# A change to a kernel

A Trainium2 kernel in raw Bass for eight cores. Each change is traced through the code before it is run; then its result is given, and at the end why.

## The inputs

From the reference program:

~~~python
D_MODEL = 1024
BATCH = 4
SEQ = 4096
DEPTH = 1
CHUNK = 64
N_META = 16
Q_BLOCK = 128
D_CONV = 512
CONV_WIDTH = 31
N_HEADS = 8
QK_NOPE = 64
QK_ROPE = 32
V_HEAD = 64
D_ATTN = N_HEADS * V_HEAD
Q_LORA = 384
KV_LORA = 256
ROPE_THETA = 10000.0
D_MIX = D_CONV + D_ATTN
D_IN = 2 * D_CONV + Q_LORA + KV_LORA + QK_ROPE
D_FF = 2816
FFN_CONV_WIDTH = 3
EPS = 1e-6
NEG = -1e30
def setup_inputs(seed: int = 0) -> dict:
    key = jax.random.key(seed)
    ks = jax.random.split(key, 24)
    f32 = jnp.float32
    def nrm(k, shape, scale):
        return jax.random.normal(k, shape, f32) * scale
    def gain(k, shape):
        return 1.0 + 0.02 * jax.random.normal(k, shape, f32)
    L = DEPTH
    return {
        'x': jax.random.normal(ks[0], (BATCH, SEQ, D_MODEL), f32),
        'meta_tokens': nrm(ks[1], (N_META, D_MODEL), 1.0),
        'mix_norm_g': gain(ks[2], (L, D_MODEL)),
        'w_in': nrm(ks[3], (L, D_MODEL, D_IN), D_MODEL ** -0.5),
        'q_norm_g': gain(ks[4], (L, Q_LORA)),
        'w_uq': nrm(ks[5], (L, Q_LORA, N_HEADS * (QK_NOPE + QK_ROPE)), Q_LORA ** -0.5),
        'kv_norm_g': gain(ks[6], (L, KV_LORA)),
        'w_ukv': nrm(ks[7], (L, KV_LORA, N_HEADS * (QK_NOPE + V_HEAD)), KV_LORA ** -0.5),
        'conv_w': nrm(ks[8], (L, CONV_WIDTH, D_CONV), CONV_WIDTH ** -0.5),
        'conv_b': nrm(ks[9], (L, D_CONV), 0.02),
        'conv_ln_g': gain(ks[10], (L, D_CONV)),
        'conv_ln_b': nrm(ks[11], (L, D_CONV), 0.02),
        'conv_out_g': gain(ks[12], (L, D_CONV)),
        'attn_out_g': gain(ks[13], (L, D_ATTN)),
        'w_out': nrm(ks[14], (L, D_MIX, D_MODEL), D_MIX ** -0.5),
        'ffn_norm_g': gain(ks[15], (L, D_MODEL)),
        'w_ffn_up': nrm(ks[16], (L, D_MODEL, 2 * D_FF), D_MODEL ** -0.5),
        'ffn_conv_w': nrm(ks[17], (L, FFN_CONV_WIDTH, 2 * D_FF), FFN_CONV_WIDTH ** -0.5),
        'ffn_conv_b': nrm(ks[18], (L, 2 * D_FF), 0.02),
        'w_ffn_down': nrm(ks[19], (L, D_FF, D_MODEL), D_FF ** -0.5),
        'final_norm_g': gain(ks[20], (D_MODEL,)),
    }
~~~

## The kernel

This version passes the check below. Parts that the changes do not touch are left out, as marked.

~~~python
import numpy as np
import ml_dtypes
from contextlib import ExitStack
import concourse.bass as bass
import concourse.mybir as mybir
from concourse.bass_utils import run_bass_kernel_spmd
F32 = mybir.dt.float32
BF = mybir.dt.bfloat16
AF = mybir.ActivationFunctionType
ALU = mybir.AluOpType
D = 1024
NWIN = 2080
HALO = 32
# ... lines 14 to 19 stand in the diff
SCALE = 96 ** -0.5
NEGM = -30000.0
UPAD = 30
V_GOUT = 0
V_CW = 8
V_CB = V_CW + 124
V_LG = V_CB + 4
V_LB = V_LG + 4
# ... lines 28 to 34 stand in the diff
        self.lo = lo
        self.hi = hi
        self.n = 0
# ... lines 38 to 43 left out
    def up(self, name, shape, dt=F32):
        sz = self._size(shape, dt)
        off = self.lo
        self.lo += sz
        assert self.lo <= self.hi, ("SBUF overflow", name, self.lo, self.hi)
        self.n += 1
        return self.nc.alloc_sbuf_tensor_at("%s_%d" % (name, self.n), list(shape), dt, offset=off)
# ... lines 51 to 56 left out
def blocks_of(n, bs=128):
    return [(r, min(bs, n - r)) for r in range(0, n, bs)]
def build():
    nc = bass.Bass("TRN2", target_bir_lowering=False)
    es = ExitStack()
    def dram(name, shape, dt=F32, out=False):
        return nc.dram_tensor(name, list(shape), dt, kind="ExternalOutput" if out else "ExternalInput")
    xw_d = dram("xw", [NWIN, D])
# ... lines 65 to 70 left out
    maskq_d = dram("maskq", [9, NWIN], BF)
    ident_d = dram("ident", [128, 128], BF)
    vecs_d = dram("vecs", [128, NV])
    gin_d = dram("gin", [128, D])
    gq_d = dram("gq", [128, 384])
    gkv_d = dram("gkv", [128, 256])
    gffn_d = dram("gffn", [128, D])
    gfin_d = dram("gfin", [128, D])
    win_d = dram("win", [128, 8, 1696])
    wuq_d = dram("wuq", [128, 3, 768])
    wk_d = dram("wk", [128, 2, 512])
    wv_d = dram("wv", [128, 2, 512])
    wout_d = dram("wout", [128, 8, D])
# ... lines 84 to 101 stand in the diff
    ckvnT = A.up("ckvnT", [128, 2, NK], BF)
    krotT = A.up("krotT", [32, NK], BF)
    cqnT = A.up("cqnT", [128, 3, NWIN], BF)
# ... lines 105 to 107 left out
    mark_lat = A.lo
    diag = A.up("diag", [128, 4, 31, 128], BF)
    uT = A.up("uT", [128, 4, UPAD + NWIN], BF)
    mark1 = A.lo
    win = A.up("win", [128, 8, 1696], BF)
    gin = A.up("gin", [128, D])
# ... lines 114 to 118 left out
    junk = A.up("junk", [128, D], BF)
    junku = A.up("junku", [128, 384], BF)
    nbs = [A.up("nb%d" % i, [128, D], BF) for i in range(2)]
# ... lines 122 to 127 left out
    A.lo = mark1
    y_sb = A.up("y_sb", [128, 4, 512])
    ybf = A.up("ybf", [128, 4, 512], BF)
    ysq = A.up("ysq", [128, 4, 512], BF)
# ... lines 132 to 137 stand in the diff
    Vt = A.up("Vt", [128, 33, 8, 65], BF)
    KTs = [A.up("KT%d" % i, [128, NK], BF) for i in range(2)]
# ... lines 140 to 142 left out
    qbf = [A.up("qbf%d" % i, [128, 768], BF) for i in range(2)]
    csq3 = A.up("csq3", [128, 17, 128])
# ... lines 145 to 164 stand in the diff
    for g in range(4):
        for bi, (r0, nb) in enumerate(blocks_of(512)):
            B1.append((xp_d, g * 512 + r0, nb, r0, g, g * 512 + r0, None, g * 4 + bi, None))
    B1.append((meta_d, 0, NMETA, 0, 4, NPRE, None, 16, None))
    B1.append((xw_d, 0, HALO, 0, 5, None, 0, None, 0))
    for g in range(4):
        for bi, (r0, nb) in enumerate(blocks_of(512)):
            B1.append((xw_d, HALO + g * 512 + r0, nb, r0, 6 + g, KOWN + g * 512 + r0, HALO + g * 512 + r0,
# ... lines 173 to 191 left out
    GL = []
# ... lines 193 to 259 left out
        for (c0, n) in key_tiles:
# ... lines 261 to 285 left out
    for u, un in enumerate(U3):
# ... lines 287 to 293 left out
        if un[0] != "E":
            slot[u] = len(slot_user)
            slot_user.append(u)
# ... lines 297 to 302 left out
    s_ocp = sem("o_copied")
    s_orc = sem("o_reciprocal")
# ... lines 305 to 356 stand in the diff
        e.dma_start(gin[:], gin_d.ap()).then_inc(s_gains, 16)
        e.dma_start(gq[:], gq_d.ap()).then_inc(s_gains, 16)
# ... lines 359 to 361 left out
        for b, (src, row, nb, r0, g, kcol, wcol, ck, cq) in enumerate(B1):
            if b >= 3:
                e.wait_ge(s_nb, b - 2)
            e.dma_start(xts[b % 3][:nb], src.ap()[row:row + nb, :]).then_inc(s_x[b % 3], 16)
# ... lines 366 to 373 left out
        for n in range(16):
            if n >= 2:
                e.wait_ge(s_wout, n - 1)
            kc, hf = n // 2, n % 2
            e.dma_start(wstage[n % 2][:], wout_d.ap()[:, kc, hf * 512:(hf + 1) * 512]).then_inc(s_wst[n % 2], 16)
        for (s, v) in END3:
# ... lines 380 to 401 stand in the diff
            e.dma_start(wuq[:, kc, :], wuq_d.ap()[:, kc, :], max_dma_last_dim=8192).then_inc(s_w3, 16)
        for kc in range(2):
            e.dma_start(wk[:, kc, :], wk_d.ap()[:, kc, :], max_dma_last_dim=8192).then_inc(s_w3, 16)
            e.dma_start(wv[:, kc, :], wv_d.ap()[:, kc, :], max_dma_last_dim=8192).then_inc(s_w3, 16)
        for (s, v) in END1 + END2:
            e.wait_ge(s, v)
        e.memset(rden[:], 0.0).then_inc(s_mem3, 1)
# ... lines 409 to 429 stand in the diff
        for t in range(STEPS1):
            b = t - 7
            if 0 <= b < NB1:
                nb = B1[b][2]
                for n in units_of(b):
                    _, kind, k = U1[n]
# ... lines 436 to 439 left out
                    if kind == "kv":
                        e.transpose(psb[:, tb, 0:nb], latkv[k % 2][:nb, 0:128], ident[:nb, :nb])
                        e.transpose(psb[:, tb, 128:128 + nb], latkv[k % 2][:nb, 128:256], ident[:nb, :nb])
                        e.transpose(psb[0:32, tb, 256:256 + nb], krot_sb[k % 2][:nb, 0:32], ident[:nb, :nb]).then_inc(s_pltr, 1)
                    else:
                        e.transpose(psb[:, tb, 0:nb], latq[k % 2][:nb, 0:128], ident[:nb, :nb])
                        e.transpose(psb[:, tb, 128:128 + nb], latq[k % 2][:nb, 128:256], ident[:nb, :nb])
                        e.transpose(psb[:, tb, 256:256 + nb], latq[k % 2][:nb, 256:384], ident[:nb, :nb]).then_inc(s_pltr, 1)
            if t in glu_at:
                m = glu_at[t]
                g, i, wcol, ntok, _ = GL[m]
# ... lines 451 to 456 left out
                for kc in range(8):
                    mm = e.matmul(ps[:, 7, 0:ntok], win[:, kc, 512 + i * 128:512 + (i + 1) * 128], nT[:, kc, 0:ntok], start=(kc == 0), stop=(kc == 7))
                mm.then_inc(s_pglu, 1)
            b = t - 5
            if 0 <= b < NB1:
                nb, r0, g = B1[b][2], B1[b][3], B1[b][4]
# ... lines 463 to 488 left out
        for ti, (c0, n) in enumerate(C2):
# ... lines 490 to 510 left out
        for bi, (c0, nk) in enumerate(key_blocks):
# ... lines 512 to 540 left out
    def pe_stage3b(e):
# ... lines 542 to 545 left out
        for t in range(len(U3) + 11):
# ... lines 547 to 555 left out
            if u in gidx:
                _, h, qc, nq, grp, first, last = U3[u]
# ... lines 558 to 563 left out
                for i, (kc0, nk, K, bi, qo) in enumerate(grp):
                    mm = e.matmul(ps[0:65, 6, qo:nq], Vt[:nk, bi, h, :], PTs[g % 2][:nk, i, qo:nq],
                                  start=(first and i == 0), stop=(last and i == len(grp) - 1))
                mm.then_inc(s_pv, 1)
            u = t
            if u in slot:
                r = slot[u]
                b0 = 2 * (r % 3)
# ... lines 572 to 577 left out
                if u in kidx:
                    _, h, c0, n = U3[u]
                    for kc in range(2):
                        mm = e.matmul(ps[0:64, b0, 0:n], wk[:, kc, h * 64:(h + 1) * 64], ckvnT[:, kc, c0:c0 + n], start=(kc == 0), stop=(kc == 1))
                    mm.then_inc(s_pk, 1)
                else:
                    _, h, qc, nq, grp, first, last = U3[u]
                    if first:
                        e.wait_ge(s_kcp, 9 * (h + 1))
# ... lines 587 to 669 stand in the diff
            b = t - 8
            if 0 <= b < NB1:
                nb, kcol, wcol = B1[b][2], B1[b][5], B1[b][6]
                for n in units_of(b):
                    tb = 2 + n % 2
                    e.wait_ge(s_pltr, n + 1)
                    if U1[n][1] == "kv":
                        src = psb[:, tb, 0:256].rearrange("p (k t) -> p k t", k=2)[:, :, 0:nb]
                        e.activation(ckvnT[:, :, kcol:kcol + nb], src, AF.Copy)
                        e.activation(krotT[0:32, kcol:kcol + nb], psb[0:32, tb, 256:256 + nb], AF.Copy).then_inc(s_latT, 1)
                    else:
                        src = psb[:, tb, 0:384].rearrange("p (k t) -> p k t", k=3)[:, :, 0:nb]
                        e.activation(cqnT[:, :, wcol:wcol + nb], src, AF.Copy).then_inc(s_latT, 1)
# ... lines 683 to 690 left out
            if 0 <= b < NB1:
                nb = B1[b][2]
                for n in units_of(b):
                    w = 256 if U1[n][1] == "kv" else 384
                    e.wait_ge(s_plat, n + 1)
                    e.activation(junku[:nb, 0:w], ps[:nb, 4 + n % 2, 0:w], AF.Square, accum_out=statu[:nb, 3 * n + 0:3 * n + 1]).then_inc(s_usq, 1)
                    e.wait_ge(s_usq, n + 1)
                    e.activation(statu[:nb, 3 * n + 1:3 * n + 2], statu[:nb, 3 * n + 0:3 * n + 1], AF.Sqrt, bias=EPS, scale=1.0 / w).then_inc(s_urt, 1)
            b = t - 4
            if 0 <= b < NB1:
                nb, r0, g = B1[b][2], B1[b][3], B1[b][4]
# ... lines 702 to 718 left out
    def act_stage2(e):
# ... lines 720 to 722 left out
        for ti, (c0, n) in enumerate(C2):
# ... lines 724 to 739 left out
            for i in range(4):
                k = ti * 4 + i
                e.wait_ge(s_t2, k + 1)
                e.activation(swT[:, i, c0:c0 + n], tmp2[k % 2][:, 0:n], AF.Silu, bias=vecs[:, V_LB + i:V_LB + i + 1],
                             scale=vecs[:, V_LG + i:V_LG + i + 1]).then_inc(s_sw, 1)
    def act_stage3a(e):
# ... lines 746 to 748 left out
        for bi, (c0, nk) in enumerate(key_blocks):
            e.wait_ge(s_pv0, bi + 1)
            src = ps[:nk, 6 + bi % 2, :].rearrange("p (h d) -> p h d", h=8)
            e.activation(Vt[:nk, bi, :, 0:64], src, AF.Copy).then_inc(s_v, 1)
        for t in range(17 + 3):
            bi = t - 3
            if bi >= 0:
                c0, nb = win_blocks[bi]
                e.wait_ge(s_pqt, bi + 1)
                src = psb[0:96, 4 + bi % 2, :].rearrange("p (h t) -> p h t", h=8)[:, :, 0:nb]
                e.activation(QT[0:96, :, c0:c0 + nb], src, AF.Copy).then_inc(s_qt, 1)
            bi = t - 1
            if 0 <= bi < 17:
                c0, nb = win_blocks[bi]
                for half in range(2):
                    e.wait_ge(s_pq, 2 * bi + half + 1)
                    if bi >= 2:
                        e.wait_ge(s_pqt, bi - 1)
                    src = ps[:nb, 2 * (bi % 2) + half, 0:384].rearrange("p (h d) -> p h d", h=4)
                    dst = qbf[bi % 2][:nb, half * 384:(half + 1) * 384].rearrange("p (h d) -> p h d", h=4)
                    e.activation(dst[:, :, 0:64], src[:, :, 0:64], AF.Copy).then_inc(s_qn, 1)
    def act_stage3b(e):
        for u, un in enumerate(U3):
            if un[0] != "G":
                continue
            _, h, qc, nq, grp, first, last = un
            g = gidx[u]
            gs, nk, qo = len(grp), grp[0][1], grp[0][4]
            b0 = 2 * (slot[u] % 3)
            e.wait_ge(s_qk, g + 1)
# ... lines 779 to 852 stand in the diff
        e.wait_ge(s_ident, 16)
        glu_at = {gl[4] + 1: m for m, gl in enumerate(GL)}
        for t in range(STEPS1):
            if t in glu_at:
                m = glu_at[t]
                g, i, wcol, ntok, _ = GL[m]
                e.wait_ge(s_sig, m + 1)
                e.tensor_tensor(uT[:, i, UPAD + wcol:UPAD + wcol + ntok], ps[:, 6, 0:ntok], sig_sb[m % 2][:, 0:ntok], ALU.mult).then_inc(s_glu, 1)
            b = t - 6
            if 0 <= b < NB1:
                nb, ck, cq = B1[b][2], B1[b][7], B1[b][8]
                for n in units_of(b):
                    _, kind, k = U1[n]
                    bank = 4 + n % 2
                    e.wait_ge(s_urt, n + 1)
                    e.reciprocal(statu[:nb, 3 * n + 2:3 * n + 3], statu[:nb, 3 * n + 1:3 * n + 2]).then_inc(s_urc, 1)
                    e.wait_ge(s_urc, n + 1)
                    if kind == "kv":
# ... lines 871 to 877 left out
                        e.tensor_tensor(rtmp[:nb, 0, :], x1, cos, ALU.mult).then_inc(s_rope, 1)
                        e.tensor_tensor(rtmp[:nb, 1, :], x2, sin, ALU.mult).then_inc(s_rope, 1)
                        e.wait_ge(s_rope, 6 * k + 2)
                        e.tensor_tensor(kr[:nb, 0:16], rtmp[:nb, 0, :], rtmp[:nb, 1, :], ALU.subtract).then_inc(s_rope, 1)
                        e.tensor_tensor(rtmp[:nb, 2, :], x2, cos, ALU.mult).then_inc(s_rope, 1)
                        e.tensor_tensor(rtmp[:nb, 3, :], x1, sin, ALU.mult).then_inc(s_rope, 1)
                        e.wait_ge(s_rope, 6 * k + 5)
                        e.tensor_tensor(kr[:nb, 16:32], rtmp[:nb, 2, :], rtmp[:nb, 3, :], ALU.add).then_inc(s_rope, 1)
# ... lines 886 to 909 left out
        for ti, (c0, n) in enumerate(C2):
# ... lines 911 to 933 left out
    def dve_stage3a(e):
# ... lines 935 to 941 left out
        for bi in range(17):
            c0, nb = win_blocks[bi]
            for half in range(2):
# ... lines 945 to 960 left out
                e.tensor_tensor(dst[:, :, 80:96], t[2], t[3], ALU.add).then_inc(s_qr, 1)
    def dve_stage3b(e):
        for t in range(len(U3) + 11):
            u = t - 10
            if u in eidx:
                _, h, qc, nq = U3[u]
# ... lines 967 to 969 left out
                e.tensor_tensor(oT[po:po + 64, h // 2, qc:qc + nq], osbs[n % 2][0:64, 0:nq], ps[0:64, 7, 0:nq], ALU.mult).then_inc(s_omul, 1)
            u = t - 5
            if u in eidx:
                _, h, qc, nq = U3[u]
# ... lines 974 to 979 left out
                e.reciprocal(rden[64:65, 0:nq], osbs[n % 2][64:65, 0:nq]).then_inc(s_orc, 1)
            u = t - 4
            if u in eidx:
                _, h, qc, nq = U3[u]
                n = eidx[u]
                e.wait_ge(s_pv, sum(1 for x in gidx if x < u))
# ... lines 986 to 989 left out
            if u in kidx:
                _, h, c0, n = U3[u]
                e.wait_ge(s_pk, kidx[u] + 1)
# ... lines 993 to 1083 stand in the diff
        block.tensor(pe_program)
        block.scalar(act_program)
        block.vector(dve_program)
# ... lines 1087 to 1090 left out
def _prep_shared(inp):
# ... lines 1092 to 1094 left out
    sh["ident"] = np.eye(128, dtype=np.float32).astype(ml_dtypes.bfloat16)
    vecs = np.zeros((128, NV), np.float32)
# ... lines 1097 to 1119 left out
    wup = f(inp["w_ffn_up"])[0].reshape(8, 128, 2, 22, 128)
# ... lines 1121 to 1191 left out
~~~

## The check

Each version is built for the chip and then run in the instruction-level simulator with its race detector on. The run must end, and the outputs must be finite and agree with the reference within bounds. A version can fail by a data race, a semaphore race, a deadlock, NaN or inf, wrong values, a read of memory that it has not written, or a refusal by the build. The simulator fills memory that was never written with NaN and refuses most reads of bytes that still belong to an earlier tile.

## Change 1, to the kernel above

~~~diff
--- before.py
+++ after.py
@@ -14,6 +14,8 @@
 NOWN = 2048
 NPRE = 2048
 NMETA = 16
+SEG = 512
+SEGW = SEG + 2
 NK = NPRE + NMETA + NOWN
 KOWN = NPRE + NMETA
 EPS = 1e-6
@@ -28,7 +30,6 @@
 V_FW = V_LB + 4
 V_FB = V_FW + 132
 NV = V_FB + 44
-FFN_MACROS = [[(32, 510), (542, 173)], [(715, 510), (1225, 173)], [(1398, 510), (1908, 172)]]
 class Arena:
     def __init__(self, nc, lo=16512, hi=229344):
         self.nc = nc
@@ -84,18 +85,21 @@
     wup_d = dram("wup", [22, 128, 8, 256])
     wdn_d = dram("wdn", [128, 22, D])
     out_d = dram("out", [NOWN, D], out=True)
+    h1_d = nc.dram_tensor("h1_spill", [NOWN, D], F32, kind="Internal")
     A = Arena(nc)
     ident = A.up("ident", [128, 128], BF)
     onesm = A.up("onesm", [128, 128], BF)
     onecol = A.up("onecol", [128, 1], BF)
     onesf = A.up("onesf", [128, 64], F32)
     vecs = A.up("vecs", [128, NV])
-    swT = A.up("swT", [128, 4, NWIN], BF)
     stat1 = A.up("stat1", [128, 34 * 3])
     statu = A.up("statu", [128, 50 * 3])
     statc = A.up("statc", [128, 18 * 6])
     statf = A.up("statf", [128, 18 * 3])
     statd = A.up("statd", [128, 18 * 3])
+    mhalf = A.up("mhalf", [128, 4])
+    mark_swT = A.lo
+    swT = A.up("swT", [128, 4, NWIN], BF)
     ps = es.enter_context(nc.psum_tensor("ps", [128, 8, 512], F32))
     psb = ps.bitcast(BF)
     mark_persist = A.lo
@@ -132,6 +136,7 @@
     stat = A.up("stat", [128, 3, 512])
     tmp2 = [A.up("tmp2_%d" % i, [128, 512]) for i in range(2)]
     A.lo = mark_lat
+    top_hi = A.hi
     wout = A.down("wout", [128, 8, D], BF)
     oT = A.down("oT", [128, 4, NWIN], BF)
     QT = A.up("QT", [128, 8, NWIN], BF)
@@ -145,20 +150,29 @@
     rt3 = A.up("rt3", [128, 4, 4, 16])
     wstage = [A.up("wst%d" % i, [128, 512]) for i in range(2)]
     A.lo = mark_persist
+    A.hi = top_hi
     gfin = A.up("gfin", [128, D])
+    nT2 = A.up("nT2", [128, 8, 4, SEGW], BF)
+    wups = [A.up("wup%d" % i, [128, 8, 256], BF) for i in range(4)]
+    mark_act = A.lo
+    actT = A.up("actT", [128, 22, 4, SEG], BF)
+    wdn = A.up("wdn", [128, 22, D], BF)
+    A.lo = mark_act
     gffn = A.up("gffn", [128, D])
-    wdn = A.up("wdn", [128, 22, D], BF)
-    h1 = A.up("h1", [128, 6, D])
-    nT2 = A.up("nT2", [128, 8, 688], BF)
-    actT = A.up("actT", [128, 22, 688], BF)
-    wups = [A.up("wup%d" % i, [128, 8, 256], BF) for i in range(2)]
-    xt5 = [A.up("xt5_%d" % i, [128, D]) for i in range(2)]
+    xt5 = [A.up("xt5_%d" % i, [128, D]) for i in range(3)]
+    h1s = [A.up("h1_%d" % i, [128, D]) for i in range(3)]
     sqs = [A.up("sq5_%d" % i, [128, 4, 128], BF) for i in range(2)]
     junk5 = A.up("junk5", [128, D], BF)
-    n2t = A.up("n2", [128, D], BF)
-    accs = [A.up("acc%d" % i, [128, 512]) for i in range(4)]
-    sgs = [A.up("sg%d" % i, [128, 512]) for i in range(2)]
-    outs = A.up("outs", [128, D])
+    n2s = [A.up("n2_%d" % i, [128, D], BF) for i in range(2)]
+    A.lo = mark_swT
+    accs = [[A.up("acc%d_%d" % (i, z), [128, SEG]) for z in range(2)] for i in range(3)]
+    sgs = [A.up("sg%d" % i, [128, SEG]) for i in range(2)]
+    A.lo = nT2_lo = mark_persist + 4096
+    h1r = [A.up("h1r%d" % i, [128, D]) for i in range(3)]
+    outs = [A.up("outs%d" % i, [128, D]) for i in range(2)]
+    junk6 = A.up("junk6", [128, D], BF)
+    exa = [A.up("exa%d" % z, [128, 22, 4, 2]) for z in range(2)]
+    ext = A.up("ext", [128, 22, 4, 2])
     def sem(name):
         return es.enter_context(nc.semaphore(name))
     B1 = []
@@ -305,52 +319,43 @@
     s_obc = sem("o_broadcast")
     s_omul = sem("o_scaled")
     END3 = [(s_omul, NE), (s_pv, NG), (s_exp, NG), (s_kcp, 72), (s_wout, 16), (s_qt, 17), (s_v, 33)]
-    BL, UP, DN = [], [], []
-    for mi, macro in enumerate(FFN_MACROS):
-        o = 0
-        hs = 0
-        bl, offs = [], []
-        for si, (s, n) in enumerate(macro):
-            offs.append(o)
-            for (r0, nb) in blocks_of(n + 2):
-                bl.append((mi, s, s - 2 + r0, nb, o + r0, hs))
-                hs += 1
-            o += n + 2
-        BL.append(bl)
-        UP.append([(j, si, offs[si], n) for j in range(22) for si, (s, n) in enumerate(macro)])
-    NBL = [len(bl) for bl in BL]
-    blo = [sum(NBL[:i]) for i in range(4)]
+    F1B = [(HALO - 2, 2)] + [(HALO + b * 128, 128) for b in range(16)]
+    NF1 = len(F1B)
+    UPU = [(j, k) for j in range(22) for k in range(4)]
     s_gains5 = sem("gains5_loaded")
-    s_actz = sem("actT_zeroed")
+    s_mhalf = sem("minus_half_set")
     s_sq5 = sem("mix_squared")
     s_pst = sem("mix_sums")
-    s_cst = sem("mix_sums_copied")
-    s_crt = sem("mix_root")
+    s_cst = sem("mix_means")
     s_crc = sem("mix_rstd")
-    s_x5 = [sem("x5_loaded%d" % i) for i in range(2)]
+    s_x5 = [sem("x5_loaded%d" % i) for i in range(3)]
     s_pmix = sem("mix_product")
     s_h = sem("h_steps")
     s_hsq = sem("h_squared")
-    s_hrt = sem("h_root")
+    s_hms = sem("h_mean")
     s_hrc = sem("h_rstd")
     s_n2 = sem("h_normed")
     s_pn2 = sem("n2_transposed")
     s_nT2 = sem("nT2_copied")
-    s_wup = [sem("wup_loaded%d" % i) for i in range(2)]
+    s_spill = sem("h_spilled")
+    s_wup = [sem("wup_loaded%d" % i) for i in range(4)]
     s_wdn = sem("wdn_loaded")
     s_pup = sem("up_product")
+    s_pux = sem("up_tail_product")
     s_acc = sem("up_biased")
     s_tap = sem("up_taps")
     s_sg = sem("up_silu")
     s_act = sem("up_gated")
+    s_ext = sem("up_tail_steps")
+    s_exs = sem("up_tail_silu")
+    s_h1r = [sem("h_reloaded%d" % i) for i in range(3)]
     s_pdn = sem("down_product")
     s_dadd = sem("down_added")
     s_dsq = sem("down_squared")
-    s_drt = sem("down_root")
+    s_dms = sem("down_mean")
     s_drc = sem("down_rstd")
     s_dout = sem("down_out")
     s_out = sem("out_stored")
-    NOUT = blo[3]
     def sp_program(e):
         e.dma_start(ident[:], ident_d.ap()).then_inc(s_ident, 16)
         e.dma_start(vecs[:], vecs_d.ap()).then_inc(s_vecs, 16)
@@ -380,22 +385,34 @@
             e.wait_ge(s, v)
         e.dma_start(gfin[:], gfin_d.ap()).then_inc(s_gains5, 16)
         e.dma_start(gffn[:], gffn_d.ap()).then_inc(s_gains5, 16)
-        for mi in range(3):
-            for k, (_, s, tok0, nb, col, hs) in enumerate(BL[mi]):
-                n = blo[mi] + k
-                if n >= 2:
-                    e.wait_ge(s_h, 4 * (n - 1))
-                e.dma_start(xt5[n % 2][:nb], xw_d.ap()[tok0:tok0 + nb, :]).then_inc(s_x5[n % 2], 16)
-            for k, (_, s, tok0, nb, col, hs) in enumerate(BL[mi]):
-                n = blo[mi] + k
-                lo = max(tok0, s)
+        for t in range(NF1 + 2):
+            if t < NF1:
+                tok0, nb = F1B[t]
+                if t >= 3:
+                    e.wait_ge(s_h, 4 * (t - 2))
+                e.dma_start(xt5[t % 3][:nb], xw_d.ap()[tok0:tok0 + nb, :]).then_inc(s_x5[t % 3], 16)
+            n = t - 2
+            if n >= 1:
+                e.wait_ge(s_h, 4 * (n + 1))
+                e.dma_start(h1_d.ap()[(n - 1) * 128:n * 128, :], h1s[n % 3][:]).then_inc(s_spill, 16)
+        e.wait_ge(s_pup, 88)
+        e.wait_ge(s_pux, 22)
+        e.wait_ge(s_spill, 16 * 16)
+        for t in range(16 + 2):
+            if t < 16:
+                if t >= 3:
+                    e.wait_ge(s_dout, t - 2)
+                e.dma_start(h1r[t % 3][:], h1_d.ap()[t * 128:(t + 1) * 128, :]).then_inc(s_h1r[t % 3], 16)
+            n = t - 2
+            if n >= 0:
                 e.wait_ge(s_dout, n + 1)
-                e.dma_start(out_d.ap()[lo - HALO:tok0 + nb - HALO, :], outs[lo - tok0:nb, :]).then_inc(s_out, 16)
-        e.wait_ge(s_out, 16 * NOUT)
+                e.dma_start(out_d.ap()[n * 128:(n + 1) * 128, :], outs[n % 2][:]).then_inc(s_out, 16)
+        e.wait_ge(s_out, 16 * 16)
     def pool_program(e):
         e.memset(onesm[:], 1.0 / 512.0).then_inc(s_mem, 1)
         e.memset(onecol[:], 1.0).then_inc(s_mem, 1)
         e.memset(onesf[:], 1.0).then_inc(s_mem, 1)
+        e.memset(mhalf[:], -0.5).then_inc(s_mhalf, 1)
         for kc in range(8):
             e.dma_start(win[:, kc, :], win_d.ap()[:, kc, :], max_dma_last_dim=8192).then_inc(s_win, 16)
         for kc in range(3):
@@ -409,21 +426,36 @@
         e.memset(Vt[:, :, :, 64:65], 1.0).then_inc(s_mem3, 1)
         for (s, v) in END3:
             e.wait_ge(s, v)
-        e.memset(actT[:], 0.0).then_inc(s_actz, 1)
-        for mi in range(3):
-            for k, (_, s, tok0, nb, col, hs) in enumerate(BL[mi]):
-                n = blo[mi] + k
-                if n >= 1:
-                    e.wait_ge(s_pst, 2 * n)
+        for j in range(4):
+            e.dma_start(wups[j][:], wup_d.ap()[j], max_dma_last_dim=8192).then_inc(s_wup[j], 16)
+        for t in range(NF1 + 4):
+            if t < NF1:
+                tok0, nb = F1B[t]
+                if t >= 1:
+                    e.wait_ge(s_pst, 2 * t)
                 e.tensor_tensor(sqs[0][:, :, 0:nb], swT[:, :, tok0:tok0 + nb], swT[:, :, tok0:tok0 + nb], ALU.mult).then_inc(s_sq5, 1)
                 e.tensor_tensor(sqs[1][:, :, 0:nb], oT[:, :, tok0:tok0 + nb], oT[:, :, tok0:tok0 + nb], ALU.mult).then_inc(s_sq5, 1)
-            for j in range(22):
-                w = mi * 22 + j
-                if w >= 2:
-                    e.wait_ge(s_pup, 2 * (w - 1))
-                e.dma_start(wups[w % 2][:], wup_d.ap()[j], max_dma_last_dim=8192).then_inc(s_wup[w % 2], 16)
-                if mi == 0:
-                    e.dma_start(wdn[:, j, :], wdn_d.ap()[:, j, :], max_dma_last_dim=8192).then_inc(s_wdn, 16)
+            n = t - 1
+            if 0 <= n < NF1:
+                nb = F1B[n][1]
+                e.wait_ge(s_cst, n + 1)
+                e.tensor_tensor(statc[:nb, 6 * n + 2:6 * n + 4], statc[:nb, 6 * n:6 * n + 2], mhalf[:nb, 0:2], ALU.pow).then_inc(s_crc, 1)
+            n = t - 3
+            if 0 <= n < NF1:
+                nb = F1B[n][1]
+                e.wait_ge(s_hms, n + 1)
+                e.tensor_tensor(statf[:nb, 3 * n + 2:3 * n + 3], statf[:nb, 3 * n + 1:3 * n + 2], mhalf[:nb, 0:1], ALU.pow).then_inc(s_hrc, 1)
+        for j in range(22):
+            if j >= 4:
+                e.wait_ge(s_pup, 4 * (j - 3))
+                e.wait_ge(s_pux, j - 3)
+                e.dma_start(wups[j % 4][:], wup_d.ap()[j], max_dma_last_dim=8192).then_inc(s_wup[j % 4], 16)
+            if j == 0:
+                e.wait_ge(s_pmix, NF1)
+            e.dma_start(wdn[:, j, :], wdn_d.ap()[:, j, :], max_dma_last_dim=8192).then_inc(s_wdn, 16)
+        for n in range(16):
+            e.wait_ge(s_dms, n + 1)
+            e.tensor_tensor(statd[:, 3 * n + 2:3 * n + 3], statd[:, 3 * n + 1:3 * n + 2], mhalf[:, 0:1], ALU.pow).then_inc(s_drc, 1)
     def pe_stage1(e):
         e.wait_ge(s_ident, 16)
         glu_at = {gl[4]: m for m, gl in enumerate(GL)}
@@ -587,83 +619,83 @@
                     for i, (kc0, nk, K, bi, qo) in enumerate(grp):
                         mm = e.matmul(ps[:nk, b0 + i, qo:nq], KTs[h % 2][0:K, kc0:kc0 + nk], QT[0:K, h, qc + qo:qc + nq], start=True, stop=True)
                     mm.then_inc(s_qk, 1)
-    def pe_stage5(e, mi):
-        bl = BL[mi]
-        n0 = blo[mi]
-        if mi == 0:
-            for (s, v) in END3:
-                e.wait_ge(s, v)
-        else:
-            e.wait_ge(s_tap, mi * 44 * 4)
-            e.wait_ge(s_dadd, 2 * n0)
-        for t in range(len(bl) + 6):
-            k = t - 6
-            if 0 <= k < len(bl):
-                n = n0 + k
-                nb = bl[k][3]
-                e.wait_ge(s_n2, n + 1)
-                if k >= 2:
-                    e.wait_ge(s_nT2, n - 1)
-                for kc in range(8):
-                    mm = e.transpose(psb[:, 4 + k % 2, kc * 128:kc * 128 + nb], n2t[:nb, kc * 128:(kc + 1) * 128], ident[:nb, :nb])
-                mm.then_inc(s_pn2, 1)
-            k = t - 3
-            if 0 <= k < len(bl):
-                n = n0 + k
-                _, s, tok0, nb, col, hs = bl[k]
-                if k >= 1:
-                    e.wait_ge(s_h, 4 * n)
-                for half in range(2):
-                    for i in range(4):
-                        e.matmul(ps[:nb, half, :], swT[:, i, tok0:tok0 + nb], wout[:, i, half * 512:(half + 1) * 512], start=(i == 0), stop=(i == 3))
-                    for i in range(4):
-                        mm = e.matmul(ps[:nb, 2 + half, :], oT[:, i, tok0:tok0 + nb], wout[:, 4 + i, half * 512:(half + 1) * 512], start=(i == 0), stop=(i == 3))
-                mm.then_inc(s_pmix, 1)
-            k = t - 1
-            if 0 <= k < len(bl):
-                n = n0 + k
-                nb = bl[k][3]
+    def pe_mix(e):
+        for (s, v) in END3:
+            e.wait_ge(s, v)
+        for t in range(NF1 + 4):
+            n = t - 1
+            if 0 <= n < NF1:
+                nb = F1B[n][1]
                 for z in range(2):
                     e.wait_ge(s_sq5, 2 * n + z + 1)
-                    if k >= 1:
-                        e.wait_ge(s_cst, 2 * (n - 1) + z + 1)
+                    if n >= 1:
+                        e.wait_ge(s_cst, n)
                     for i in range(4):
-                        mm = e.matmul(ps[:nb, 6 + z, 0:1], sqs[z][:, i, 0:nb], onecol[:, 0:1], start=(i == 0), stop=(i == 3))
+                        mm = e.matmul(ps[:nb, 7, z:z + 1], sqs[z][:, i, 0:nb], onecol[:, 0:1], start=(i == 0), stop=(i == 3))
                     mm.then_inc(s_pst, 1)
-        e.wait_ge(s_nT2, n0 + len(bl))
-        for k, (j, si, c0, n) in enumerate(UP[mi]):
-            uq = mi * 44 + k
-            w = mi * 22 + j
-            if si == 0:
-                e.wait_ge(s_wup[w % 2], 16 * (w // 2 + 1))
-            if k >= 3:
-                e.wait_ge(s_tap, 4 * (uq - 2))
-            b0 = 2 * (k % 3)
+            n = t - 2
+            if 0 <= n < NF1:
+                tok0, nb = F1B[n]
+                for half in range(2):
+                    u = 2 * n + half
+                    b0 = 2 * (u % 3)
+                    if u >= 3:
+                        e.wait_ge(s_h, 2 * (u - 2))
+                    for i in range(4):
+                        e.matmul(ps[:nb, b0, :], swT[:, i, tok0:tok0 + nb], wout[:, i, half * 512:(half + 1) * 512], start=(i == 0), stop=(i == 3))
+                    for i in range(4):
+                        mm = e.matmul(ps[:nb, b0 + 1, :], oT[:, i, tok0:tok0 + nb], wout[:, 4 + i, half * 512:(half + 1) * 512], start=(i == 0), stop=(i == 3))
+                    mm.then_inc(s_pmix, 1)
+            n = t - 4
+            if 0 <= n < NF1:
+                nb = F1B[n][1]
+                e.wait_ge(s_n2, n + 1)
+                if n >= 1:
+                    e.wait_ge(s_nT2, n)
+                for kc in range(8):
+                    mm = e.transpose(psb[:, 6, kc * 128:kc * 128 + nb], n2s[n % 2][:nb, kc * 128:(kc + 1) * 128], ident[:nb, :nb])
+                mm.then_inc(s_pn2, 1)
+    def pe_up(e):
+        e.wait_ge(s_nT2, NF1)
+        e.wait_ge(s_h, 4 * NF1)
+        for m, (j, k) in enumerate(UPU):
+            if k == 0:
+                e.wait_ge(s_wup[j % 4], 16 * (j // 4 + 1))
+            if m >= 3:
+                e.wait_ge(s_tap, 4 * (m - 2))
+            b0 = 2 * (m % 3)
             for z in range(2):
                 for kc in range(8):
-                    mm = e.matmul(ps[:, b0 + z, 0:n + 2], wups[w % 2][:, kc, z * 128:(z + 1) * 128], nT2[:, kc, c0:c0 + n + 2], start=(kc == 0), stop=(kc == 7))
+                    mm = e.matmul(ps[:, b0 + z, :], wups[j % 4][:, kc, z * 128:(z + 1) * 128], nT2[:, kc, k, 0:SEG], start=(kc == 0), stop=(kc == 7))
             mm.then_inc(s_pup, 1)
-        e.wait_ge(s_act, (mi + 1) * 44)
-        if mi == 0:
-            e.wait_ge(s_wdn, 16 * 22)
-        for k, (_, s, tok0, nb, col, hs) in enumerate(bl):
-            n = n0 + k
-            if k == 0:
-                e.wait_ge(s_tap, (mi + 1) * 44 * 4)
-            if k >= 2:
-                e.wait_ge(s_dadd, 2 * (n - 1))
-            b0 = 4 + 2 * (k % 2)
+            if k == 3:
+                for z in range(2):
+                    for kc in range(8):
+                        mm = e.matmul(ps[:, 6 + z, j * 16:(j + 1) * 16], wups[j % 4][:, kc, z * 128:(z + 1) * 128], nT2[:, kc, :, SEG - 2:SEG + 2],
+                                      start=(j == 0 and kc == 0), stop=(kc == 7), skip_group_check=True)
+                mm.then_inc(s_pux, 1)
+    def pe_down(e):
+        e.wait_ge(s_act, 88)
+        e.wait_ge(s_ext, 13)
+        e.wait_ge(s_wdn, 16 * 22)
+        e.wait_ge(s_tap, 4 * 88)
+        for n in range(16):
+            b0 = 2 * (n % 4)
+            if n >= 4:
+                e.wait_ge(s_dadd, 2 * (n - 3))
+            k, r = n // 4, (n % 4) * 128
             for half in range(2):
                 for j in range(22):
-                    mm = e.matmul(ps[:nb, b0 + half, :], actT[:, j, col:col + nb], wdn[:, j, half * 512:(half + 1) * 512], start=(j == 0), stop=(j == 21))
+                    mm = e.matmul(ps[:, b0 + half, :], actT[:, j, k, r:r + 128], wdn[:, j, half * 512:(half + 1) * 512], start=(j == 0), stop=(j == 21))
             mm.then_inc(s_pdn, 1)
     def pe_program(e):
         pe_stage1(e)
         pe_stage2(e)
         pe_stage3a(e)
         pe_stage3b(e)
-        for mi in range(3):
-            pe_stage5(e, mi)
+        pe_mix(e)
+        pe_up(e)
+        pe_down(e)
     def act_stage1(e):
         glu_at = {gl[4] + 1: m for m, gl in enumerate(GL)}
         for t in range(STEPS1):
@@ -779,74 +811,64 @@
             if g >= 2:
                 e.wait_ge(s_pv, g - 1)
             e.activation(PTs[g % 2][:nk, 0:gs, qo:nq], ps[:nk, b0:b0 + gs, qo:nq], AF.Exp, scale=SCALE).then_inc(s_exp, 1)
-    def act_stage5(e, mi):
-        bl = BL[mi]
-        n0 = blo[mi]
-        if mi == 0:
-            for (s, v) in END3:
-                e.wait_ge(s, v)
-        for t in range(len(bl) + 7):
-            k = t - 7
-            if 0 <= k < len(bl):
-                n = n0 + k
-                nb, col = bl[k][3], bl[k][4]
+    def act_mix(e):
+        for (s, v) in END3:
+            e.wait_ge(s, v)
+        for t in range(NF1 + 4):
+            n = t - 4
+            if 0 <= n < NF1:
+                nb = F1B[n][1]
                 e.wait_ge(s_pn2, n + 1)
-                if mi >= 1:
-                    e.wait_ge(s_pup, mi * 44)
-                src = psb[:, 4 + k % 2, :].rearrange("p (k t) -> p k t", k=8)[:, :, 0:nb]
-                e.activation(nT2[:, :, col:col + nb], src, AF.Copy).then_inc(s_nT2, 1)
-            k = t - 5
-            if 0 <= k < len(bl):
-                n = n0 + k
-                nb, hs = bl[k][3], bl[k][5]
+                src = psb[:, 6, :].rearrange("p (k t) -> p k t", k=8)
+                if n == 0:
+                    e.activation(nT2[:, :, 0, 0:2], src[:, :, 0:2], AF.Copy).then_inc(s_nT2, 1)
+                else:
+                    k, r = (n - 1) // 4, ((n - 1) % 4) * 128
+                    if r == 384 and k < 3:
+                        e.activation(nT2[:, :, k + 1, 0:2], src[:, :, 126:128], AF.Copy)
+                    e.activation(nT2[:, :, k, 2 + r:2 + r + 128], src[:, :, 0:128], AF.Copy).then_inc(s_nT2, 1)
+            n = t - 2
+            if 0 <= n < NF1:
+                nb = F1B[n][1]
                 e.wait_ge(s_h, 4 * n + 4)
-                e.activation(junk5[:nb], h1[:nb, hs, :], AF.Square, accum_out=statf[:nb, 3 * n + 0:3 * n + 1]).then_inc(s_hsq, 1)
+                e.activation(junk5[:nb], h1s[n % 3][:nb], AF.Square, accum_out=statf[:nb, 3 * n:3 * n + 1]).then_inc(s_hsq, 1)
                 e.wait_ge(s_hsq, n + 1)
-                e.activation(statf[:nb, 3 * n + 1:3 * n + 2], statf[:nb, 3 * n + 0:3 * n + 1], AF.Sqrt, bias=EPS, scale=1.0 / D).then_inc(s_hrt, 1)
-            k = t - 2
-            if 0 <= k < len(bl):
-                n = n0 + k
-                nb = bl[k][3]
-                for z in range(2):
-                    e.wait_ge(s_pst, 2 * n + z + 1)
-                    e.activation(statc[:nb, 6 * n + 3 * z:6 * n + 3 * z + 1], ps[:nb, 6 + z, 0:1], AF.Copy).then_inc(s_cst, 1)
-                    e.wait_ge(s_cst, 2 * n + z + 1)
-                    e.activation(statc[:nb, 6 * n + 3 * z + 1:6 * n + 3 * z + 2], statc[:nb, 6 * n + 3 * z:6 * n + 3 * z + 1], AF.Sqrt, bias=EPS, scale=1.0 / 512).then_inc(s_crt, 1)
-        NU = len(UP[mi])
-        for t in range(NU + 2):
-            k = t - 2
-            if 0 <= k < NU:
-                uq = mi * 44 + k
-                j, si, c0, n = UP[mi][k]
-                e.wait_ge(s_tap, 4 * uq + 4)
-                if uq >= 2:
-                    e.wait_ge(s_act, uq - 1)
-                e.activation(sgs[uq % 2][:, 0:n], accs[2 * (uq % 2)][:, 0:n], AF.Silu).then_inc(s_sg, 1)
-            k = t
-            if k < NU:
-                uq = mi * 44 + k
-                j, si, c0, n = UP[mi][k]
-                e.wait_ge(s_pup, uq + 1)
-                if uq >= 2:
-                    e.wait_ge(s_act, uq - 1)
+                e.activation(statf[:nb, 3 * n + 1:3 * n + 2], statf[:nb, 3 * n:3 * n + 1], AF.Identity, bias=EPS, scale=1.0 / D).then_inc(s_hms, 1)
+    def act_up(e):
+        e.wait_ge(s_pmix, 2 * NF1)
+        for t in range(88 + 3):
+            m = t - 1
+            if 0 <= m < 88:
+                j, k = UPU[m]
+                e.wait_ge(s_pup, m + 1)
+                if m >= 3:
+                    e.wait_ge(s_act, m - 2)
                 for z in range(2):
                     cc = j + 22 * z
-                    e.activation(accs[2 * (uq % 2) + z][:, 0:n], ps[:, 2 * (k % 3) + z, 2:n + 2], AF.Identity,
+                    e.activation(accs[m % 3][z][:], ps[:, 2 * (m % 3) + z, :], AF.Identity,
                                  bias=vecs[:, V_FB + cc:V_FB + cc + 1], scale=vecs[:, V_FW + cc * 3 + 2:V_FW + cc * 3 + 3]).then_inc(s_acc, 1)
-        for k in range(len(bl)):
-            n = n0 + k
-            nb, hs = bl[k][3], bl[k][5]
+            m = t - 2
+            if 0 <= m < 88:
+                e.wait_ge(s_tap, 4 * m + 2)
+                if m >= 2:
+                    e.wait_ge(s_act, m - 1)
+                e.activation(sgs[m % 2][:, 0:SEG - 2], accs[m % 3][0][:, 2:SEG], AF.Silu).then_inc(s_sg, 1)
+        e.wait_ge(s_ext, 12)
+        e.activation(ext[:], exa[0][:], AF.Silu).then_inc(s_exs, 1)
+    def act_down(e):
+        for n in range(16):
             e.wait_ge(s_dadd, 2 * n + 2)
-            e.activation(junk5[:nb], h1[:nb, hs, :], AF.Square, accum_out=statd[:nb, 3 * n + 0:3 * n + 1]).then_inc(s_dsq, 1)
+            e.activation(junk6[:], h1r[n % 3][:], AF.Square, accum_out=statd[:, 3 * n:3 * n + 1]).then_inc(s_dsq, 1)
             e.wait_ge(s_dsq, n + 1)
-            e.activation(statd[:nb, 3 * n + 1:3 * n + 2], statd[:nb, 3 * n + 0:3 * n + 1], AF.Sqrt, bias=EPS, scale=1.0 / D).then_inc(s_drt, 1)
+            e.activation(statd[:, 3 * n + 1:3 * n + 2], statd[:, 3 * n:3 * n + 1], AF.Identity, bias=EPS, scale=1.0 / D).then_inc(s_dms, 1)
     def act_program(e):
         act_stage1(e)
         act_stage2(e)
         act_stage3a(e)
         act_stage3b(e)
-        for mi in range(3):
-            act_stage5(e, mi)
+        act_mix(e)
+        act_up(e)
+        act_down(e)
     def dve_stage1(e):
         e.memset(uT[:, :, 0:UPAD], 0.0).then_inc(s_upad, 1)
         e.wait_ge(s_vecs, 16)
@@ -993,91 +1015,108 @@
                 if h >= 2:
                     e.wait_ge(s_qk, last_group_of_head[h - 2] + 1)
                 e.tensor_copy(KTs[h % 2][0:64, c0:c0 + n], ps[0:64, 2 * (slot[u] % 3), 0:n]).then_inc(s_kcp, 1)
-    def dve_stage5(e, mi):
-        bl = BL[mi]
-        n0 = blo[mi]
-        if mi == 0:
-            for (s, v) in END3:
-                e.wait_ge(s, v)
-            e.wait_ge(s_gains5, 32)
-            e.wait_ge(s_actz, 1)
-        for t in range(len(bl) + 6):
-            k = t - 5
-            if 0 <= k < len(bl):
-                n = n0 + k
-                nb, hs = bl[k][3], bl[k][5]
-                e.wait_ge(s_hrt, n + 1)
-                e.reciprocal(statf[:nb, 3 * n + 2:3 * n + 3], statf[:nb, 3 * n + 1:3 * n + 2]).then_inc(s_hrc, 1)
+    def dve_mix(e):
+        for (s, v) in END3:
+            e.wait_ge(s, v)
+        e.wait_ge(s_gains5, 32)
+        e.wait_ge(s_mhalf, 1)
+        for t in range(NF1 + 4):
+            n = t - 1
+            if 0 <= n < NF1:
+                nb = F1B[n][1]
+                e.wait_ge(s_pst, 2 * n + 2)
+                e.tensor_scalar(statc[:nb, 6 * n:6 * n + 2], ps[:nb, 7, 0:2], 1.0 / 512, EPS, ALU.mult, ALU.add).then_inc(s_cst, 1)
+            n = t - 2
+            if 0 <= n < NF1:
+                nb = F1B[n][1]
+                e.wait_ge(s_crc, n + 1)
+                e.wait_ge(s_x5[n % 3], 16 * (n // 3 + 1))
+                if n >= 4:
+                    e.wait_ge(s_spill, 16 * (n - 3))
+                for half in range(2):
+                    u = 2 * n + half
+                    b0 = 2 * (u % 3)
+                    hv = h1s[n % 3][:nb, half * 512:(half + 1) * 512]
+                    e.wait_ge(s_pmix, u + 1)
+                    e.scalar_tensor_tensor(hv, ps[:nb, b0, :], statc[:nb, 6 * n + 2:6 * n + 3], xt5[n % 3][:nb, half * 512:(half + 1) * 512], ALU.mult, ALU.add).then_inc(s_h, 1)
+                    e.wait_ge(s_h, 2 * u + 1)
+                    e.scalar_tensor_tensor(hv, ps[:nb, b0 + 1, :], statc[:nb, 6 * n + 3:6 * n + 4], hv, ALU.mult, ALU.add).then_inc(s_h, 1)
+            n = t - 3
+            if 0 <= n < NF1:
+                nb = F1B[n][1]
                 e.wait_ge(s_hrc, n + 1)
-                if n >= 1:
-                    e.wait_ge(s_pn2, n)
-                e.scalar_tensor_tensor(n2t[:nb], h1[:nb, hs, :], statf[:nb, 3 * n + 2:3 * n + 3], gffn[:nb], ALU.mult, ALU.mult).then_inc(s_n2, 1)
-            k = t - 4
-            if 0 <= k < len(bl):
-                n = n0 + k
-                nb, hs = bl[k][3], bl[k][5]
-                for z in range(2):
-                    e.wait_ge(s_crt, 2 * n + z + 1)
-                    e.reciprocal(statc[:nb, 6 * n + 3 * z + 2:6 * n + 3 * z + 3], statc[:nb, 6 * n + 3 * z + 1:6 * n + 3 * z + 2]).then_inc(s_crc, 1)
-                e.wait_ge(s_crc, 2 * n + 2)
-                e.wait_ge(s_pmix, n + 1)
-                e.wait_ge(s_x5[n % 2], 16 * (n // 2 + 1))
-                if mi >= 1:
-                    e.wait_ge(s_dout, blo[mi - 1] + min(hs + 1, NBL[mi - 1]))
-                for half in range(2):
-                    hv = h1[:nb, hs, half * 512:(half + 1) * 512]
-                    e.scalar_tensor_tensor(hv, ps[:nb, half, :], statc[:nb, 6 * n + 2:6 * n + 3], xt5[n % 2][:nb, half * 512:(half + 1) * 512], ALU.mult, ALU.add).then_inc(s_h, 1)
-                    e.wait_ge(s_h, 4 * n + 2 * half + 1)
-                    e.scalar_tensor_tensor(hv, ps[:nb, 2 + half, :], statc[:nb, 6 * n + 5:6 * n + 6], hv, ALU.mult, ALU.add).then_inc(s_h, 1)
-        NU = len(UP[mi])
-        for t in range(NU + 2):
-            k = t - 2
-            if 0 <= k < NU:
-                uq = mi * 44 + k
-                j, si, c0, n = UP[mi][k]
-                e.wait_ge(s_sg, uq + 1)
-                if mi >= 1 and k == 0:
-                    e.wait_ge(s_pdn, n0)
-                e.tensor_tensor(actT[:, j, c0 + 2:c0 + 2 + n], sgs[uq % 2][:, 0:n], accs[2 * (uq % 2) + 1][:, 0:n], ALU.mult).then_inc(s_act, 1)
-            k = t - 1
-            if 0 <= k < NU:
-                uq = mi * 44 + k
-                j, si, c0, n = UP[mi][k]
+                if n >= 2:
+                    e.wait_ge(s_pn2, n - 1)
+                e.scalar_tensor_tensor(n2s[n % 2][:nb], h1s[n % 3][:nb], statf[:nb, 3 * n + 2:3 * n + 3], gffn[:nb], ALU.mult, ALU.mult).then_inc(s_n2, 1)
+    def dve_up(e):
+        for t in range(88 + 3):
+            m = t - 1
+            if 0 <= m < 88:
+                j, k = UPU[m]
                 for z in range(2):
                     cc = j + 22 * z
-                    ac = accs[2 * (uq % 2) + z][:, 0:n]
-                    bank = 2 * (k % 3) + z
-                    e.wait_ge(s_acc, 2 * uq + 2)
-                    e.scalar_tensor_tensor(ac, ps[:, bank, 1:n + 1], vecs[:, V_FW + cc * 3 + 1:V_FW + cc * 3 + 2], ac, ALU.mult, ALU.add).then_inc(s_tap, 1)
-                    e.wait_ge(s_tap, 4 * uq + 2 * z + 1)
-                    e.scalar_tensor_tensor(ac, ps[:, bank, 0:n], vecs[:, V_FW + cc * 3:V_FW + cc * 3 + 1], ac, ALU.mult, ALU.add).then_inc(s_tap, 1)
-        for t in range(len(bl) + 1):
-            k = t - 1
-            if k >= 0:
-                n = n0 + k
-                nb, hs = bl[k][3], bl[k][5]
-                e.wait_ge(s_drt, n + 1)
-                e.reciprocal(statd[:nb, 3 * n + 2:3 * n + 3], statd[:nb, 3 * n + 1:3 * n + 2]).then_inc(s_drc, 1)
+                    ac = accs[m % 3][z][:, 2:SEG]
+                    bank = 2 * (m % 3) + z
+                    e.wait_ge(s_acc, 2 * m + z + 1)
+                    e.scalar_tensor_tensor(ac, ps[:, bank, 1:SEG - 1], vecs[:, V_FW + cc * 3 + 1:V_FW + cc * 3 + 2], ac, ALU.mult, ALU.add).then_inc(s_tap, 1)
+                    e.wait_ge(s_tap, 4 * m + 2 * z + 1)
+                    e.scalar_tensor_tensor(ac, ps[:, bank, 0:SEG - 2], vecs[:, V_FW + cc * 3:V_FW + cc * 3 + 1], ac, ALU.mult, ALU.add).then_inc(s_tap, 1)
+            m = t - 2
+            if 0 <= m < 88:
+                j, k = UPU[m]
+                e.wait_ge(s_sg, m + 1)
+                e.wait_ge(s_tap, 4 * m + 4)
+                if m == 0:
+                    e.wait_ge(s_spill, 16 * 16)
+                    e.wait_ge(s_pn2, NF1)
+                    e.wait_ge(s_hsq, NF1)
+                    e.wait_ge(s_pst, 2 * NF1)
+                e.tensor_tensor(actT[:, j, k, 0:SEG - 2], sgs[m % 2][:, 0:SEG - 2], accs[m % 3][1][:, 2:SEG], ALU.mult).then_inc(s_act, 1)
+        e.wait_ge(s_pux, 22)
+        for z in range(2):
+            x = ps[:, 6 + z, 0:352].rearrange("p (j k c) -> p j k c", j=22, k=4)
+            ck = 6 * z
+            for tap in (2, 1, 0):
+                wv_ = vecs[:, V_FW + 66 * z:V_FW + 66 * (z + 1)].rearrange("p (j w) -> p j w", w=3)[:, :, tap:tap + 1]
+                wb = wv_.unsqueeze(3).broadcast_to([128, 22, 4, 2])
+                if tap == 2:
+                    e.tensor_tensor(exa[z][:], x[:, :, :, 2:4], wb, ALU.mult).then_inc(s_ext, 1)
+                else:
+                    if tap == 0:
+                        e.wait_ge(s_ext, ck + 3)
+                    e.tensor_tensor(ext[:], x[:, :, :, tap:tap + 2], wb, ALU.mult).then_inc(s_ext, 1)
+                    e.wait_ge(s_ext, ck + (2 if tap == 1 else 4))
+                    e.tensor_tensor(exa[z][:], exa[z][:], ext[:], ALU.add).then_inc(s_ext, 1)
+            e.wait_ge(s_ext, ck + 5)
+            fb = vecs[:, V_FB + 22 * z:V_FB + 22 * (z + 1)].unsqueeze(2).unsqueeze(3).broadcast_to([128, 22, 4, 2])
+            e.tensor_tensor(exa[z][:], exa[z][:], fb, ALU.add).then_inc(s_ext, 1)
+        e.wait_ge(s_ext, 12)
+        e.wait_ge(s_exs, 1)
+        e.tensor_tensor(actT[:, :, :, SEG - 2:SEG], ext[:], exa[1][:], ALU.mult).then_inc(s_ext, 1)
+    def dve_down(e):
+        for t in range(16 + 1):
+            n = t
+            if n < 16:
+                b0 = 2 * (n % 4)
+                e.wait_ge(s_pdn, n + 1)
+                e.wait_ge(s_h1r[n % 3], 16 * (n // 3 + 1))
+                for half in range(2):
+                    hv = h1r[n % 3][:, half * 512:(half + 1) * 512]
+                    e.tensor_tensor(hv, ps[:, b0 + half, :], hv, ALU.add).then_inc(s_dadd, 1)
+            n = t - 1
+            if n >= 0:
                 e.wait_ge(s_drc, n + 1)
-                if n >= 1:
-                    e.wait_ge(s_out, 16 * n)
-                e.scalar_tensor_tensor(outs[:nb], h1[:nb, hs, :], statd[:nb, 3 * n + 2:3 * n + 3], gfin[:nb], ALU.mult, ALU.mult).then_inc(s_dout, 1)
-            k = t
-            if k < len(bl):
-                n = n0 + k
-                nb, hs = bl[k][3], bl[k][5]
-                b0 = 4 + 2 * (k % 2)
-                e.wait_ge(s_pdn, n + 1)
-                for half in range(2):
-                    hv = h1[:nb, hs, half * 512:(half + 1) * 512]
-                    e.tensor_tensor(hv, ps[:nb, b0 + half, :], hv, ALU.add).then_inc(s_dadd, 1)
+                if n >= 2:
+                    e.wait_ge(s_out, 16 * (n - 1))
+                e.scalar_tensor_tensor(outs[n % 2][:], h1r[n % 3][:], statd[:, 3 * n + 2:3 * n + 3], gfin[:], ALU.mult, ALU.mult).then_inc(s_dout, 1)
     def dve_program(e):
         dve_stage1(e)
         dve_stage2(e)
         dve_stage3a(e)
         dve_stage3b(e)
-        for mi in range(3):
-            dve_stage5(e, mi)
+        dve_mix(e)
+        dve_up(e)
+        dve_down(e)
     with nc.Block() as block:
         block.sync(sp_program)
         block.gpsimd(pool_program)
~~~

### Trace

1. Hunks in the diff's order.
   - Constants: SEG 512, SEGW 514; FFN_MACROS goes.
   - DRAM scratch h1_d is added; mhalf is added and swT moves after it.
   - top_hi; FFN arena with nT2, four wups, actT, wdn, three xt5, three h1s; accs over swT; h1r, outs, junk6, exa, ext over nT2.
   - Semaphores: s_spill, s_pux, s_ext, s_exs, s_hms, s_dms, s_h1r and others.
   - SP: x loads, spills, reloads, stores.
   - Pool: mhalf, squares, pow, wup and wdn loads.
   - PE, ACT, DVE: mix, up and down replace stage5, on banks 0 to 7.

2. Space. The fixed tiles up to swT come to about 4032 bytes with padding, so mark_swT is near 20544 and mark_persist near 37184 (swT is 16640). gfin ends at 41280, nT2 (32896) at 74176, wups (16384) at 90560, actT (90112) at 180672, wdn (45056) at 225728. The limit is 229344 if no earlier tile came from the top, leaving about 3.6 KiB. Padding could shift this by tens of bytes only. accs plus sgs take 16384, inside swT. h1r to ext take about 24640, inside nT2. It fits.

3. Does the wdn load overwrite oT and wout while mix still reads them? oT starts at 196320 and wout at 212960, both under wdn. The line is `e.wait_ge(s_pmix, NF1)`, 17, yet s_pmix ends at 34. But Pool has already run its loop to n = 16 and passed `e.wait_ge(s_hms, n + 1)` at 17. ACT made that after s_h 68, and DVE made those steps after s_pmix 34. All mix products are therefore done; closed by s_hms.

4. Does actT overwrite the mix temporaries? The first gate, m = 0, waits s_spill 256, s_pn2 17, s_hsq 17 and s_pst 34. gffn and xt5 are read by DVE itself, up to its s_n2 17, which PE waited for before it made s_pn2 17. Closed. accs over swT: `e.wait_ge(s_pmix, 2 * NF1)` precedes, and PE had waited on s_sq5. h1r over nT2: SP waits s_pup 88 and s_pux 22. exa: DVE waits s_pux 22.

5. Banks. pst uses bank 7, columns 0 and 1, guarded by s_cst; z = 1 with start clears bits, not the finished column 0. Transposes use bank 6, guarded by s_nT2. Mix units rotate 0 to 5 with `e.wait_ge(s_h, 2 * (u - 2))`, freeing unit u-3. Tail products in banks 6 and 7 set start only at j = 0, kc = 0; later columns find clear bits and overwrite, as the Trainium skill says of such groups on disjoint columns. Up tiles wait s_tap 4*(m-2). Down waits s_tap 352 and s_ext 13.

6. Values. Column c of segment k is token k*512 + c - 2. Main outputs 0 to 509 use columns 0 to 511; the tail takes columns 510 to 513 for outputs 510 and 511. Copy `nT2[:, :, k + 1, 0:2]` fills the overlap from tokens 126 and 127. Block 0 fills segment 0's two. Tail steps: s_ext 1 to 6, then 7 to 12, with waits ck+2, ck+3, ck+4, ck+5. All agree. Operands have three free dimensions; pow on Pool touches SBUF only.

7. Cycles. Pool step t needs pst(t-1), which PE does first in step t; PE's step t-1 transposes block t-5, whose n2 needs Pool's hrc(t-5) from step t-2. SP's load t needs block t-3, its spill t-2 needs that block only. No cycle in mix; in down, load t needs dout t-2, which depends on loads up to t-1. No cycle.

8. Does `e.wait_ge(s_spill, 16 * (n - 3))` name one set of increments? h1s has three slots, and DVE at n = 4 rewrites slot 1, which spill 1 reads; the wait is 16. SP issues spill n after `e.wait_ge(s_h, 4 * (n + 1))`: spill 1 at s_h 8, spill 2 at 12, spill 3 at 16. DVE reaches n = 4 with s_h at 16. Nothing on SP between spills waits on s_spill. So spills 1, 2 and 3 can all be in flight, each adding 16 to one semaphore.

9. The Trainium skill on DMA says that engines finish independently, that completion is not FIFO per issuing engine, and that with two DMAs in flight on one semaphore the wait can be met by the later one's increments. Thus, counted on `s_spill` alone, the value 16 can be made partly by spill 2 or 3; the `s_x5` wait ahead of it is not weighed here. Mid trip n = 10: wait 112 intends spills 1 to 7, while 8 and 9 may be adding. Last, n = 16: wait 208, spills 14 and 15 loose. The same form recurs from n = 4.

10. The same form is in down: `e.wait_ge(s_out, 16 * (n - 1))` with two outs slots. At n = 2 it waits 16 for store 0, but store 1 is issued after s_dout 2, already reached by DVE. Counted on `s_out` alone, store 1's increments can meet it. The replaced code waited `16 * n` on one tile, so only one store was in flight. The other rotating loads, s_x5, s_wup and s_h1r, have one semaphore per slot, with the reuse waits holding the next.

11. Weighing. Space, banks, values and cycles close. The s_spill wait at n = 4 is met first and stands on the order of the program, with s_out behind it. The same looseness could be named a data race on h1s, but its root would be a wait that several increments can satisfy. Forecast: a semaphore race on s_spill. The doubt is whether the detector takes same-queue stores as ordered.

Verdict before the run: it fails with a semaphore race (chance of passing: 24 in 100).

### Result

The version failed with a semaphore race.

~~~text
SemaphoreRace: DVE (I-16899) waits for semaphore $204 out_stored >= 224, which can be met by SP (I-409) (incremented it to 224) and also by SP (I-411) (incremented it to 240): on hardware the wait may pass after either.
~~~

## Trying a fix

Step 10 found it: 224 is `16 * (n - 1)` at n = 15, I-409 is store 13 and I-411 store 14, both in flight on `out_stored`. Each slot needs its own semaphore; `s_spill` (steps 8 and 9) is mended alike.

~~~diff
--- before.py
+++ after.py
@@ -338,5 +338,5 @@
     s_pn2 = sem("n2_transposed")
     s_nT2 = sem("nT2_copied")
-    s_spill = sem("h_spilled")
+    s_spill = [sem("h_spilled%d" % i) for i in range(3)]
     s_wup = [sem("wup_loaded%d" % i) for i in range(4)]
     s_wdn = sem("wdn_loaded")
@@ -356,5 +356,5 @@
     s_drc = sem("down_rstd")
     s_dout = sem("down_out")
-    s_out = sem("out_stored")
+    s_out = [sem("out_stored%d" % i) for i in range(2)]
     def sp_program(e):
         e.dma_start(ident[:], ident_d.ap()).then_inc(s_ident, 16)
@@ -395,8 +395,9 @@
             if n >= 1:
                 e.wait_ge(s_h, 4 * (n + 1))
-                e.dma_start(h1_d.ap()[(n - 1) * 128:n * 128, :], h1s[n % 3][:]).then_inc(s_spill, 16)
+                e.dma_start(h1_d.ap()[(n - 1) * 128:n * 128, :], h1s[n % 3][:]).then_inc(s_spill[n % 3], 16)
         e.wait_ge(s_pup, 88)
         e.wait_ge(s_pux, 22)
-        e.wait_ge(s_spill, 16 * 16)
+        for i, v in enumerate((5, 6, 5)):
+            e.wait_ge(s_spill[i], 16 * v)
         for t in range(16 + 2):
             if t < 16:
@@ -407,6 +408,7 @@
             if n >= 0:
                 e.wait_ge(s_dout, n + 1)
-                e.dma_start(out_d.ap()[n * 128:(n + 1) * 128, :], outs[n % 2][:]).then_inc(s_out, 16)
-        e.wait_ge(s_out, 16 * 16)
+                e.dma_start(out_d.ap()[n * 128:(n + 1) * 128, :], outs[n % 2][:]).then_inc(s_out[n % 2], 16)
+        for i in range(2):
+            e.wait_ge(s_out[i], 16 * 8)
     def pool_program(e):
         e.memset(onesm[:], 1.0 / 512.0).then_inc(s_mem, 1)
@@ -1033,5 +1035,5 @@
                 e.wait_ge(s_x5[n % 3], 16 * (n // 3 + 1))
                 if n >= 4:
-                    e.wait_ge(s_spill, 16 * (n - 3))
+                    e.wait_ge(s_spill[n % 3], 16 * ((n - 1) // 3))
                 for half in range(2):
                     u = 2 * n + half
@@ -1068,5 +1070,6 @@
                 e.wait_ge(s_tap, 4 * m + 4)
                 if m == 0:
-                    e.wait_ge(s_spill, 16 * 16)
+                    for i, v in enumerate((5, 6, 5)):
+                        e.wait_ge(s_spill[i], 16 * v)
                     e.wait_ge(s_pn2, NF1)
                     e.wait_ge(s_hsq, NF1)
@@ -1108,5 +1111,5 @@
                 e.wait_ge(s_drc, n + 1)
                 if n >= 2:
-                    e.wait_ge(s_out, 16 * (n - 1))
+                    e.wait_ge(s_out[n % 2], 16 * (n // 2))
                 e.scalar_tensor_tensor(outs[n % 2][:], h1r[n % 3][:], statd[:, 3 * n + 2:3 * n + 3], gfin[:], ALU.mult, ALU.mult).then_inc(s_dout, 1)
     def dve_program(e):
~~~

Each reuse wait now counts only transfers of its own slot, and the next transfer there is issued after the DVE step behind that wait. Spills 1 to 16 split 5, 6 and 5 over slots 0, 1 and 2; stores split 8 and 8. Three more semaphores are needed. A wrong count could deadlock or race, but the counts close. The remaining risk is a second fault in the new tail or overlays that the first report hid. Chance of passing: 84 in 100.

The patched version passed the check.

The run confirms that the patched version passes the check; it was not run on a chip. The patch cures the fault: each reuse wait counts one slot's stores or spills, and both rotations keep their depth, so no overlap is given up. The `s_spill` hunks were not tested alone. `e.wait_ge(s_pmix, NF1)`, 17 of 34, could be tidied to `2 * NF1`; the earlier s_hms wait already covers it.

## Why change 1 failed

The rule is that, with two DMAs in flight on one semaphore and neither ordered against the other or against the wait, a wait for less than their total does not tell whose increments filled the count. The Trainium skill on DMA gives the ground. The starting kernel waited `16 * n` on a single `outs`, so only one store was in flight. A chip can be harmed: the skill page records stale data from such sharing, and here DVE may overwrite `outs[1]` while its store still reads it (not run).

The trace in hindsight. Step 10 came nearest: it describes the form of the `s_out` wait, at n = 2, where the report is at n = 15. Step 11 put the wrong semaphore forward, "a semaphore race on s_spill"; the pair reported was its second candidate. Why the report fell on the wait at n = 15 and not on an earlier one is not shown.

Step 7 says dout t-2 "depends on loads up to t-1"; it is reached at DVE trip t-2, after the add of block t-2, so loads up to t-2. The absence of a cycle stands.

The `s_spill` counts of steps 8 and 9 recount correctly (16, 112, 208). That wait was not reported; the patched version gives each slot its own semaphore, at n = 4 waiting `s_spill[1]` for 16. DVE passed it in the failing run before it came to the reported wait.

Settled for the `s_out` pair: the detector holds that either of two stores issued in turn from SP can meet the wait, which ends the doubt of step 11. Step 2 rested on no earlier tile having come from the top, which the printed lines do not show; the patched version builds with the same tiles, so they fit.

To carry over. When one output tile becomes two rotating tiles, check whether the store wait, now one store behind, can be met by a store that it does not count. If the next store on that semaphore is ordered neither after the wait nor after the increments that the wait counts, and no earlier wait has already shown the waiter that the counted stores are complete, its increments can meet the count.
